# A change to a kernel

A Trainium2 kernel in raw Bass. Each change is traced through the code before it is run; then its result is given, and at the end why.

## The inputs

From the reference program:

~~~python
D_MODEL = 1024
BATCH = 1
SEQ = 256
DEPTH = 2
N_MIXERS = 4
PLE_DIM = 256
ALPHA = (2 * DEPTH) ** 0.25
BETA_INIT = (8 * DEPTH) ** -0.25
LN_EPS = 1e-5
GM_CHUNK = 128
GM_WIDTH = 2 * D_MODEL
GM_GROUPS = 8
FOX_HEADS = 16
FOX_HEAD_DIM = D_MODEL // FOX_HEADS
FOX_BLOCK = 128
GDN_HEADS = 8
GDN_DK = 128
GDN_DV = 128
GDN_CONV = 4
GDN_CHUNK = 64
SSD_INNER = 2 * D_MODEL
SSD_HEAD_DIM = 64
SSD_HEADS = SSD_INNER // SSD_HEAD_DIM
SSD_GROUPS = 4
SSD_STATE = 128
SSD_CONV = 4
SSD_CHUNK = 64
D_FF = 3584
N_EXPERTS = 8
TOP_K = 2
N_LAYERS_PER_MIXER = tuple((DEPTH - m + N_MIXERS - 1) // N_MIXERS for m in range(N_MIXERS))
N_DENSE = (DEPTH + 1) // 2
N_MOE = DEPTH // 2
kernel_name = "hybrid_interleaved_gmlp_fox_gdn_ssd_moe"
~~~

The reference program's inputs, by name, type and shape:

~~~text
x: float32 [1, 256, 1024]
p: float32 [2, 1, 256, 256]
ln_g: float32 [2, 2, 1024]
ln_b: float32 [2, 2, 1024]
gm_w_in: float32 [1, 1024, 4096]
gm_b_in: float32 [1, 4096]
gm_ln_g: float32 [1, 2048]
gm_ln_b: float32 [1, 2048]
gm_w_s: float32 [1, 8, 128, 128]
gm_b_s: float32 [1, 8, 128]
gm_w_out: float32 [1, 2048, 1024]
fox_w_in: float32 [1, 1024, 3088]
fox_b_f: float32 [1, 16]
fox_w_out: float32 [1, 1024, 1024]
gdn_w_in: float32 [0, 1024, 4112]
gdn_conv_w: float32 [0, 4, 3072]
gdn_a_log: float32 [0, 8]
gdn_dt_bias: float32 [0, 8]
gdn_norm_g: float32 [0, 128]
gdn_w_out: float32 [0, 1024, 1024]
ssd_w_in: float32 [0, 1024, 5152]
ssd_conv_w: float32 [0, 4, 3072]
ssd_conv_b: float32 [0, 3072]
ssd_dt_bias: float32 [0, 32]
ssd_a_log: float32 [0, 32]
ssd_d: float32 [0, 32]
ssd_norm_g: float32 [0, 2048]
ssd_w_out: float32 [0, 2048, 1024]
ffn_w_gate: float32 [1, 1024, 3584]
ffn_w_up: float32 [1, 1024, 3584]
ffn_w_down: float32 [1, 3584, 1024]
moe_w_router: float32 [1, 1024, 8]
moe_w_gate: float32 [1, 8, 1024, 3584]
moe_w_up: float32 [1, 8, 1024, 3584]
moe_w_down: float32 [1, 8, 3584, 1024]
ple_w_gate: float32 [2, 1024, 1024]
ple_b_gate: float32 [2, 1024]
ple_w_proj: float32 [2, 256, 1024]
~~~

## The kernel

This version passes the check below. Parts that the changes do not touch are left out, as marked.

~~~python
from contextlib import ExitStack
import concourse.bass as bass
from concourse import mybir
F32 = mybir.dt.float32
F32R = mybir.dt.float32r
BF16 = mybir.dt.bfloat16
I32 = mybir.dt.int32
ALU = mybir.AluOpType
ACT = mybir.ActivationFunctionType
AX = mybir.AxisListType.X
P = 128
W = 512
RAW = 6
SPL = 3
RING = 16
PANEL = 1792
CAP = 96
G3 = 32
FEW = 2
CUT = 64
LN_EPS = 1e-5
def build_trunk(nc, x, p, ln_g, ln_b, gm_w_in, gm_b_in, gm_ln_g, gm_ln_b, gm_w_s, gm_b_s, gm_w_out,
                fox_w_in, fox_b_f, fox_w_out, ffn_w_gate, ffn_w_up, ffn_w_down,
                moe_w_router, moe_w_gate, moe_w_up, moe_w_down, ple_w_gate, ple_b_gate, ple_w_proj, out):
    _, S, D = x.shape
    DEPTH = p.shape[0]
    PD = p.shape[3]
    T = S // P
    KD = D // P
    GW = gm_w_out.shape[1]
    GG = gm_w_s.shape[1]
    GC = GW // GG
    H = fox_b_f.shape[1]
    DH = D // H
    FA = DH + 2
    F = ffn_w_down.shape[1]
    NE = moe_w_router.shape[2]
# ... lines 38 to 42 left out
    N_GIN = 2 * GW // W
# ... lines 44 to 53 left out
    NPAN = F // PANEL
    QTR = PANEL // 4
    CH = PANEL // P
    SLOT = PANEL
    X_BLK = 24
    N_RING = NE * NPAN * X_BLK
    CYC = N_RING // RING
    ROUNDS = -(-S // CAP)
    NQ = CAP * 4
    assert N_RING % RING == 0 and F % PANEL == 0 and QTR == CH * G3 and RING * SLOT == (RAW + 2 * SPL + 2) * 4 * W
    assert ROUNDS * CAP >= S and CAP == 3 * G3
    BIG = NE - FEW
    assert CUT == 2 * G3
    def cut_to(e):
        return CUT if e >= BIG else CAP
# ... lines 69 to 95 stand in the diff
        return (6, 7) if narrow(b) else (6, 7, 0)
# ... lines 97 to 99 left out
    GATE_BANKS = (2, 3, 5, 4)
# ... lines 101 to 103 left out
    ROWS = BIG * CAP + FEW * CUT
# ... lines 105 to 109 left out
    cursor = [base]
    def at(name, shape, dt, offset=None):
        size = 4
        for n in shape[1:]:
            size *= n
        if offset is None:
            offset = cursor[0]
            cursor[0] += (size + 31) // 32 * 32
        return nc.alloc_sbuf_tensor_at(name, shape, dt, offset=offset), offset + (size + 31) // 32 * 32
# ... lines 119 to 122 left out
    ring, _ = at("ring", [P, RING, SLOT], F32, ring_at)
    raw_at = cursor[0]
    raw = keep("raw", [P, RAW, 4, W])
# ... lines 126 to 131 stand in the diff
    par_b = keep("par_b", [P, 4, D])
    xl, _ = at("xl", [P, T, D], F32R, par_b_at)
    par_a = cursor[0]
    b_in, end_a = at("b_in", [P, 2 * GW], F32)
    ln0, _ = at("ln0", [P, 4, D], F32, par_a)
    oth, nxt = at("oth", [P, KD // 2, S], F32R, par_a)
    otl, nxt = at("otl", [P, KD // 2, S], F32R, nxt)
    pn1, nxt = at("pn1", [P, T, PD], F32, nxt)
    pth1, nxt = at("pth1", [P, PD // P, S], F32R, nxt)
# ... lines 141 to 147 stand in the diff
    nxt = max(nxt, e_nxt)
# ... lines 149 to 155 stand in the diff
    iota_at = cursor[0]
    iota_i = keep("iota_i", [P, P], I32)
    iota = keep("iota", [P, P])
# ... lines 159 to 161 left out
    upper_b, nxt = at("upper_b", [P, P], BF16, mask_at)
    ones_b, _ = at("ones_b", [P, P], BF16, mask_at + 2 * P)
# ... lines 164 to 204 left out
    slots_e, w_nxt = at("slots_e", [P, T, NE], F32, w_nxt)
# ... lines 206 to 215 left out
    slots = keep("slots", [P, T, ROUNDS * NE])
# ... lines 217 to 226 left out
    u, nxt = at("u", [P, T, GW], F32, ph)
    v, nxt = at("v", [P, T, GW], F32, nxt)
    ws_raw, _ = at("ws_raw", [P, GG, P], F32, ph)
    ws_t, end = at("ws_t", [P, GG, P], F32, nxt)
    acc, nxt = at("acc", [P, T, D], F32, ph)
    xh, _ = at("xh", [P, T, D], F32R, ph)
    bth, nxt = at("bth", [P, 4, S], F32R, nxt)
    btl, nxt = at("btl", [P, 4, S], F32R, nxt)
    ptl1, _ = at("ptl1", [P, PD // P, S], F32R, nxt + 4 * W)
    sg, nxt = at("sg", [P, T, W], F32, nxt)
    hb, nxt = at("hb", [P, T, W], F32, nxt)
    per_layer = nxt
    spare, _ = at("spare", [P, 2, 4, W], F32R, ph + 4 * T * D)
    assert ph + 4 * T * D + 4 * 8 * W == per_layer
    end = max(end, nxt)
    xt, nxt = at("xt", [P, 2, KD, NQ], F32, ph + 4 * T * D)
    rows_in, _ = at("rows_in", [P, 3, D], F32, ph + 4 * T * D)
# ... lines 244 to 248 left out
    pn0, nxt = at("pn0", [P, T, PD], F32, per_layer)
    pth, nxt = at("pth", [P, PD // P, S], F32R, nxt)
    ptl, nxt = at("ptl", [P, PD // P, S], F32R, nxt)
    turned_hb, _ = at("turned_hb", [P, 4, S], F32, nxt)
    bth2, half_pp = at("bth2", [P, 4, S], F32R, nxt)
    btl2, _ = at("btl2", [P, 4, S], F32R, half_pp)
    pp0, nxt = at("pp0", [P, T, D], F32, nxt)
    end = max(end, nxt)
    sig = acc
    q_nat, nxt = at("q_nat", [P, T, H, FA], F32, ph)
    k_nat, nxt = at("k_nat", [P, T, H, FA], F32, nxt)
    v_nat, nxt = at("v_nat", [P, T, D], F32, nxt)
    qk_t, nxt = at("qk_t", [P, 2, 2 * S], F32, nxt)
    prob, nxt = at("prob", [P, 3, 3 * P], F32, nxt)
    prob_t, nxt = at("prob_t", [P, 2, 3 * P], F32, nxt)
# ... lines 264 to 268 left out
    ps = [nc.alloc_psum_tensor(f"ps{i}", [P, W], F32) for i in range(8)]
# ... lines 270 to 272 left out
    raw_landed2 = [sem(f"raw_landed2_{i}") for i in range(4)]
    streams = [dict(hi=sem(f"hi_split{i}"), lo=sem(f"lo_split{i}"), used=sem(f"used{i}"),
                    tp=sem(f"tp_filled{i}"), tp_hi=sem(f"tp_hi{i}"), tp_lo=sem(f"tp_lo{i}"),
                    var=sem(f"ln_var{i}"), std=sem(f"ln_std{i}"), h=sem(f"h_ready{i}"),
                    gb=sem(f"gate_biased{i}"), gs=sem(f"gate_sigmoid{i}"))
               for i in range(2)]
# ... lines 279 to 346 left out
    xh_ready = sem("xh_ready")
    xl_ready = sem("xl_ready")
# ... lines 349 to 351 left out
    every_ready = sem("every_ready")
    gx_full = sem("gx_full")
    gx_act = sem("gx_act")
    gx_dve = sem("gx_dve")
# ... lines 356 to 369 left out
    last_gate = sem("last_gate")
    proj_copied = sem("proj_copied")
# ... lines 372 to 385 left out
    NB = NE * NPAN
# ... lines 387 to 404 left out
    block = whole.enter_context(nc.Block())
# ... lines 406 to 416 left out
        for i, nb in enumerate(GIN_ORDER):
# ... lines 418 to 433 left out
        def block_loads(first, g0, gate, up, j, skip=0):
# ... lines 435 to 441 left out
        def swiglu_loads(first, g0, gate, up, down, headed=False):
# ... lines 443 to 454 left out
        for nb in range(2):
            for half in range(2):
                load(cols(ple_w_gate[0], nb * W, half))
        for nb in range(N_FIN):
# ... lines 459 to 526 left out
    def _(pool):
        step = [0]
# ... lines 529 to 576 left out
        def norms(dst, layer, s):
            for n in range(2):
                bcast(dst[:, 2 * n, :], ln_g[layer, n], s)
                bcast(dst[:, 2 * n + 1, :], ln_b[layer, n], s)
        pool.wait_ge(gm_biased, 2 * N_GIN)
# ... lines 582 to 591 stand in the diff
        pool.dma_start(pn1[:, :, :], p[1, 0].rearrange("(m p) n -> p m n", p=P)).then_inc(pn_landed[1], 16)
# ... lines 593 to 597 left out
        def gather_rows(first, rows):
            for i in range(2 * T):
                if i == 3:
                    pool.wait_ge(rows_added, first + 1)
# ... lines 602 to 609 left out
        with pool.If(pool.value_load(cnt_i[0:1, 0:1], min_val=0, max_val=S + CAP - CUT) > CAP):
            pool.wait_ge(rows_ready, 2)
# ... lines 612 to 619 stand in the diff
        def round_hi(g, times=1):
            slot, ss = g % RAW, g % SPL
            act.wait_ge(raw_landed[slot], 16 * (g // RAW + 1))
            if g >= SPL:
                act.wait_ge(s0["used"], g - SPL + 1)
            nc.scalar.copy(split[:, ss, 0], raw[:, slot]).then_inc(s0["hi"], times)
        def gate_hi(n):
            act.wait_ge(raw_landed2[n], 16)
# ... lines 628 to 634 left out
        def tp_hi(dst, n=W, which=0):
            st = streams[which]
# ... lines 637 to 640 left out
        def stream_t(dst, q, m):
            return dst[:, 4 * q:4 * q + 4, m * P:(m + 1) * P]
        def ln_sqrt(k, which=0, m=slice(None)):
            act.wait_ge(streams[which]["var"], k)
            nc.scalar.activation(std[:, m], var[:, m], ACT.Sqrt).then_inc(streams[which]["std"], 1)
        def stream_hi(which=0):
# ... lines 647 to 649 left out
        def norm_sqrt(k, m, which=0):
            ln_sqrt((0 if which else 1 + (k - 1) * T) + m + 1, which, slice(m, m + 1))
        def tile_hi(m, which=0):
            for q in range(2):
                tp_hi(stream_t(hth, q, m), W, which)
# ... lines 655 to 742 left out
        def ple(g0, ready, last):
            st = streams[0]
            for nb in range(2):
# ... lines 746 to 749 left out
                for m in range(T):
                    act.wait_ge(st["gb"], nb * T + m + 1)
                    part = sig[:, m, nb * W:(nb + 1) * W]
# ... lines 753 to 758 stand in the diff
                for nb in range(2):
                    pieces = 2 if nb == 1 and m == T - 1 else 1
                    for i in range(pieces):
                        act.wait_ge(st["gb"], 2 * m + nb + i + 1)
                        part = sig[:, m, nb * W + i * (W // pieces):nb * W + (i + 1) * (W // pieces)]
                        nc.scalar.activation(part, part, ACT.Sigmoid).then_inc(st["gs"], 1)
# ... lines 765 to 773 left out
        def small_out(times, bank, n, tok=slice(0, S)):
# ... lines 775 to 780 left out
        def fin_out(i):
            act.wait_ge(s0["used"], G_FIN + 2 * i + 2)
            what, half = FIN_COLS[i] // 2, FIN_COLS[i] % 2
            for m in range(T):
                bank = ps[((i + 1) % 2 * 2 if i < 3 else 0) + m]
                if what < 2:
                    dst = (q_nat, k_nat)[what][:, m, half * (H // 2):(half + 1) * (H // 2), 0:DH]
# ... lines 788 to 850 left out
        nc.scalar.copy(xh[:, 0, :], h[:, 0, :]).then_inc(xh_ready, 1)
        tile_hi(1)
        act.wait_ge(s0["h"], H_NORM3 + 2 * T)
# ... lines 854 to 868 stand in the diff
        def store(e, ready, reuse, copied, row):
            b = FINISHED.index(e) % 2
# ... lines 871 to 873 left out
            if e >= BIG:
                nc.scalar.copy(y_out[:, b, 0:W], ps[5][:, :]).then_inc(y_copied, 2)
# ... lines 876 to 880 left out
            nc.scalar.copy(y_out[:, b, 0:W], ps[2][:, :]).then_inc(y_copied, 1)
            nc.scalar.copy(y_out[:, b, W:W + 2 * P], ps[3][:, 0:2 * P]).then_inc(y_copied, 1)
            act.wait_ge(y_copied, copied)
            act.dma_start(table[bass.ds(row, CAP), 0:3 * 2 * P], y_out[0:CAP, b, :]).then_inc(y_stored[b], 16)
            act.dma_start(table[bass.ds(row, CAP), 3 * 2 * P:D].rearrange("(g p) n -> p g n", g=3),
# ... lines 886 to 892 stand in the diff
                if b or r is not None:
                    act.wait_ge(bt_ready, hid0 + b)
                banks = gate_banks(b)
# ... lines 896 to 905 stand in the diff
                    done = ORDER[b - 1][0]
                    n = FINISHED.index(done)
                    store(done, used0 + (G_MOE + down_at(b - 1) + 8),
                          None if r is None and n < 2 else store0 + 32 * (n // 2),
                          copy0 + 2 * (n + 1), row0 + (1 + first_row(done)))
# ... lines 911 to 917 stand in the diff
        most = act.value_load(cnt_i[0:1, 0:1], min_val=0, max_val=S + CAP - CUT)
        experts(None, range(NB - 1))
        with act.If(most > CAP):
            experts(None, [NB - 1])
            act.wait_ge(rows_added, 2 * T)
            with act.Fori(1, ROUNDS) as r:
                store(NE - 1, act.snap(G_MOE + r * N_RING), act.snap(r * (32 * NE // 2) - 32), act.snap(r * (2 * NE)),
                      act.snap(r * ROWS - (CUT - 1)))
                for b in range(2):
# ... lines 927 to 933 stand in the diff
            for m in range(T):
                nc.scalar.mul(acc[:, m, :], h[:, m, :], ALPHA).then_inc(acc_init, 1)
        with act.If(most <= CAP):
# ... lines 937 to 950 stand in the diff
        s0 = streams[0]
        step = [0, 0]
        def seq(ins, which=0):
            s = (dve_step, dve_step2)[which]
            step[which] += 1
            ins.then_inc(s, 1)
            dve.wait_ge(s, step[which])
        def rest_lo(g, times=1):
            slot, ss = g % RAW, g % SPL
# ... lines 960 to 967 left out
        def tp_lo(dst, hi, n=W, which=0):
            st = streams[which]
# ... lines 970 to 974 left out
        def stream_t(dst, q, m):
            return dst[:, 4 * q:4 * q + 4, m * P:(m + 1) * P]
        def stream_lo(q, m, which=0):
            tp_lo(stream_t(htl, q, m), stream_t(hth, q, m), W, which)
        def ln_var(n_stats, which=0):
# ... lines 980 to 983 left out
        def ln_rstd(k, which=0, m=slice(None)):
# ... lines 985 to 990 left out
        def centre(t, m, part, gain, which=0):
# ... lines 992 to 996 left out
        def acc_stats(m, half, which=0):
# ... lines 998 to 1006 stand in the diff
# ... lines 1007 to 1014 left out
                nc.vector.tensor_scalar(var[:, m:m + 1], mv[:, m, 1:2], LN_EPS, None, ALU.add)\
                    .then_inc(streams[which]["var"], 1)
                if m == T - 1 and meanwhile is not None:
                    meanwhile(1)
                for half in range(2):
                    part = slice(half * W, (half + 1) * W)
                    seq(centre(acc, m, part, par[:, 2 * n, part]), which)
# ... lines 1022 to 1029 stand in the diff
                    dve.wait_ge(s0["used"], g_end)
# ... lines 1031 to 1198 left out
        def ple(g0, pp, last):
            st = streams[0]
            for nb in range(2):
# ... lines 1202 to 1206 left out
                dve.wait_ge(st["used"], g0 + 2 + 2 * nb)
                for m in range(T):
                    nc.vector.tensor_tensor(sig[:, m, part], ps[2 * (1 - nb) + m][:, :], ple_b[:, 0, part], ALU.add)\
                        .then_inc(st["gb"], 1)
                for m in range(T):
                    dve.wait_ge(st["gs"], nb * T + m + 1)
                    seq(nc.vector.tensor_tensor(sig[:, m, part], sig[:, m, part], pp[:, m, part], ALU.mult))
                    nc.vector.tensor_tensor(h[:, m, part], h[:, m, part], sig[:, m, part], ALU.add)\
# ... lines 1215 to 1224 stand in the diff
                    for i in range(pieces):
                        part = slice(nb * W + i * n, nb * W + (i + 1) * n)
                        nc.vector.tensor_tensor(sig[:, m, part], ps[GATE_BANKS[2 * m + nb]][:, i * n:(i + 1) * n],
                                                ple_b[:, 1, part], ALU.add).then_inc(st["gb"], 1)
                    for i in range(pieces):
                        part = slice(nb * W + i * n, nb * W + (i + 1) * n)
                        dve.wait_ge(st["gs"], 2 * m + nb + i + 1)
                        seq(nc.vector.tensor_tensor(sig[:, m, part], sig[:, m, part], pp1[:, m, part], ALU.mult), 1)
                        nc.vector.tensor_tensor(h[:, m, part], h[:, m, part], sig[:, m, part], ALU.add)\
                            .then_inc(st["h"], 1)
        def gate_rest(i):
            rest_lo(G_PLE + 1 + i)
# ... lines 1237 to 1318 left out
        def select(e):
# ... lines 1320 to 1337 stand in the diff
                .then_inc(xl_ready, 1)
# ... lines 1339 to 1351 left out
        def wide(t):
            return t.rearrange("p (m a) -> p m a", a=1).broadcast_to([P, T, NE])
        seq(nc.vector.tensor_tensor(member[:, :, :], eqk[:, :, :], wide(two8[:, :, 1]), ALU.is_ge))
        nc.vector.tensor_tensor(gap[:, :], top8[:, :, 1], top8[:, :, 0], ALU.subtract).then_inc(gap_ready, 1)
# ... lines 1356 to 1362 stand in the diff
        def square(t, of_row):
# ... lines 1364 to 1370 left out
        def by_place(dst, src):
            for m in range(T):
# ... lines 1373 to 1378 stand in the diff
            nc.vector.tensor_copy(expert_i[:, :], expert_f[:, :]).then_inc(placed, 1)
# ... lines 1380 to 1407 left out
        def rows_to_gather():
            for e in range(NE):
# ... lines 1410 to 1425 stand in the diff
                                                  op0=ALU.mult, op1=ALU.add)
# ... lines 1427 to 1433 left out
                                           in1=acc[:, m, :], op0=ALU.mult, op1=ALU.add).then_inc(rows_added, 1)
# ... lines 1435 to 1441 stand in the diff
                for q, bank in enumerate(banks):
                    last = q == len(banks) - 1
                    dve.wait_ge(e_silu, silu0 + (3 * b + (3 if last else q + 1)))
                    ins = nc.vector.tensor_tensor(m_sg[:, q, :], ps[bank][:, 0:QTR], m_sg[:, q, :], ALU.mult)
                    if last:
                        ins.then_inc(e_hid, 1)
# ... lines 1448 to 1451 left out
            def turn_hidden(b):
                dve.wait_ge(e_hid, hid0 + (b + 1))
                if 0 < b < NB - 1:
                    dve.wait_ge(s0["used"], used0 + (G_MOE + down_at(b - 1) + 8))
# ... lines 1456 to 1461 left out
                last.then_inc(bt_ready, 1)
# ... lines 1463 to 1472 stand in the diff
                    select(slice(e, e + 1) if r is None else bass.ds(dve.snap(r * NE + e), 1))
# ... lines 1474 to 1481 stand in the diff
        dve.wait_ge(route_ready, 1)
        most = dve.value_load(cnt_i[0:1, 0:1], min_val=0, max_val=S + CAP - CUT)
        experts(None, range(NB - 1))
        with dve.If(most > CAP):
            experts(None, [NB - 1])
# ... lines 1487 to 1495 stand in the diff
            for r in range(1, ROUNDS):
                for a, z in ((0, BIG), (BIG, NE)):
# ... lines 1498 to 1519 left out
    def _(pe):
        s0 = streams[0]
        def mm(o, a, b, start, stop):
            return nc.tensor.matmul(o, a, b, start=start, stop=stop)
# ... lines 1524 to 1529 left out
        def turn(srcs, which=0):
# ... lines 1531 to 1538 left out
        def turned(which=0):
# ... lines 1540 to 1542 left out
        def cols_granules(g, banks, st=s0, g_of=None, fresh=None, between=None):
# ... lines 1544 to 1556 left out
        def cols_by_tile(g, banks, fresh, between=None):
# ... lines 1558 to 1572 left out
        def rows_granule(g, ah, al, k0, first, final, banks=(0, 1, 2, 3)):
# ... lines 1574 to 1611 left out
        def keep_busy(bank, n, wide=False):
            a, b = (ident, ident) if wide else (ident_b, ones_b)
            for _ in range(n):
                mm(ps[bank][:, 0:P], a[:, :], b[:, :], True, True)
# ... lines 1616 to 1672 left out
        def turn_half(q, which=0):
# ... lines 1674 to 1677 left out
        def turn_tile(m, which=0, between=None):
            for q in range(2):
                n_h[0] += 1
                if q and between is not None:
                    between()
                pe.wait_ge(streams[which]["h"], n_h[0])
                turn(quarter(h, m, q), which)
# ... lines 1685 to 1687 left out
        def down(gv, gs, n0, between=None):
# ... lines 1689 to 1709 left out
        def dense_block(j, gj, between=None):
# ... lines 1711 to 1723 left out
        for m in range(T):
            pe.wait_ge(s0["tp_lo"], nt[0] - T + m + 1)
            tok = slice(m * P, (m + 1) * P)
            for i in range(2):
# ... lines 1728 to 1730 left out
                for kk in range(2):
                    if i:
                        pe.wait_ge(s0["lo"] if kk else down_lo, gd + 1 if kk else 1)
# ... lines 1734 to 1739 left out
        def ple(g0, fresh, between):
# ... lines 1741 to 1764 stand in the diff
        rows_granule(G_PLE, pth, ptl, 0, True, True, banks=(4, 5, 0, 1))
# ... lines 1766 to 1768 left out
        def small(bank, n, wsh, wsl, fresh, tiles=range(T)):
            for m in tiles:
                tok = slice(m * P, (m + 1) * P)
# ... lines 1772 to 1779 left out
        def small_turn(bank, n, times, tiles=range(T)):
# ... lines 1781 to 1930 left out
        pe.wait_ge(proj_copied, 3 * T)
        small(4, NE, wrh, wrl, fresh, (1,))
        small_turn(5, NE, 3, (1,)).then_inc(lg_full, 1)
        keep_busy(7, 26)
        pe.wait_ge(mem_ready, T)
# ... lines 1936 to 1974 stand in the diff
            def gate_up(b):
                e = ORDER[b][0]
                for which, banks in enumerate((gate_banks(b), up_banks(b))):
                    for k in range(KD):
                        slot = landed(gu_at(b) + which * KD + k)
                        for q, bank in enumerate(banks):
                            if which == 1 and k == 0 and bank in gate_banks(b):
                                pe.wait_ge(e_silu, silu0 + (3 * b + gate_banks(b).index(bank) + 1))
                            for t in range(4):
                                if narrow(b):
# ... lines 1985 to 1992 stand in the diff
                pe.wait_ge(bt_ready, hid0 + (b + 1))
                j = ORDER[b][1]
                bt = m_bt_last if b == NB - 1 else m_bt
                got = 0
                first = down_at(b) % RING
                for c in range(CH):
# ... lines 1999 to 2007 left out
                    else:
                        for t, q, n in PIECES:
                            grp, n0 = (t, q) if t < 3 else (q, 3)
# ... lines 2011 to 2016 left out
            def select_turn():
                pe.wait_ge(sel_ready, sel0 + 1)
                for m in range(T):
                    last = nc.tensor.transpose(ps[4][0:CAP, m * P:(m + 1) * P], sel[:, m, :], ident[:, :])
                last.then_inc(st_full, 1)
# ... lines 2022 to 2038 stand in the diff
                    e, j = ORDER[b - 1]
                    if j == 0 and e not in (0, BIG):
                        pe.wait_ge(y_copied, copy0 + 2 * (FINISHED.index(e - 1) + 1))
# ... lines 2042 to 2044 left out
        def last_stage(sel_done):
            for m in range(T):
                for half in range(2):
                    if m == 0:
                        pe.wait_ge((last_low, last_high)[half], 1)
                        pe.wait_ge(st_copied, sel_done)
# ... lines 2051 to 2061 stand in the diff
        with pe.If(most <= CAP):
            last_stage(1)
# ... lines 2064 to 2070 stand in the diff
_INS = ["x", "p", "ln_g", "ln_b", "gm_w_in", "gm_b_in", "gm_ln_g", "gm_ln_b", "gm_w_s", "gm_b_s", "gm_w_out",
        "fox_w_in", "fox_b_f", "fox_w_out", "ffn_w_gate", "ffn_w_up", "ffn_w_down",
        "moe_w_router", "moe_w_gate", "moe_w_up", "moe_w_down", "ple_w_gate", "ple_b_gate", "ple_w_proj"]
def kernel(**inputs):
# ... lines 2075 to 2080 left out
    for name in _INS:
        a = _np.ascontiguousarray(inputs[name])
        arrays[f"in_{name}_dram"] = a
        args.append(nc.dram_tensor(f"in_{name}_dram", a.shape, _mybir.dt.from_np(a.dtype), kind="ExternalInput").ap())
    shape = _np.shape(inputs["x"])
    args.append(nc.dram_tensor("out_dram", shape, _mybir.dt.float32, kind="ExternalOutput").ap())
# ... lines 2087 to 2089 left out
~~~

## The check

Each version is built for the chip and then run in the instruction-level simulator with its race detector on. The run must end, and the outputs must be finite and agree with the reference within bounds. A version can fail by a data race, a semaphore race, a deadlock, NaN or inf, wrong values, a read of memory that it has not written, or a refusal by the build. The simulator fills memory that was never written with NaN and refuses most reads of bytes that still belong to an earlier tile.

## Change 1, to the kernel above

~~~diff
--- before.py
+++ after.py
@@ -69,27 +69,22 @@
     def first_row(e):
         return e * CAP if e < BIG else BIG * CAP + (e - BIG) * CUT
     def block_order():
-        wide = [(e, j) for e in range(1, BIG) for j in range(NPAN)]
-        few = [(e, j) for e in range(BIG, NE) for j in range(NPAN)]
-        between = len(few) - NPAN
-        order = [(0, j) for j in range(NPAN)]
-        for i, block in enumerate(wide):
-            order.append(block)
-            for k in range(between):
-                if (k + 1) * len(wide) // (between + 1) == i + 1:
-                    order.append(few[k])
-        return order + few[between:]
+        order = [(e, j) for e in range(BIG) for j in range(NPAN)]
+        order.insert(1, (BIG, 0))
+        order.insert(6, (BIG, 1))
+        return order + [(NE - 1, j) for j in range(NPAN)]
     ORDER = block_order()
     FINISHED = [e for e, j in ORDER if j == NPAN - 1]
-    assert len(ORDER) == NE * NPAN and FINISHED[-1] == NE - 1
+    assert FEW == 2 and NPAN == 2 and len(ORDER) == NE * NPAN and FINISHED[-1] == NE - 1
     def narrow(b):
         return ORDER[b][0] >= BIG
     def block_before(b):
         same = [a for a in range(b) if narrow(a) == narrow(b)]
         return same[-1] if same else None
-    FIRST_BANKS = (3, 5)
-    REST_BANKS = (2, 3, 5)
-    NGX = 2 + 2 * KD
+    GX_BANK = (0, 1, 4, 6, 7, 0, 1, 4, 3, 5, 2, 3, 5, 2, 3, 5)
+    XT_AT = (0, 2, 3, 4, 5, 6, 1, 7)
+    EXPERTS_AT = (((0, 0, 1), (1, BIG, 1), (2, 1, 2)), ((0, 3, 3), (3, NE - 1, 1)))
+    HALF_1 = 1
     def gate_banks(b):
         return (0, 1) if narrow(b) else (0, 1, 4)
     def up_banks(b):
@@ -126,6 +121,7 @@
     split = keep("split", [P, SPL, 2, 4, W], F32R)
     split1, _ = at("split1", [P, SPL + 1, 2, 4, W], F32R, raw_at + (RAW - 2) * 4 * 4 * W)
     hth_at = cursor[0]
+    ht, _ = at("ht", [P, KD, S], F32, hth_at)
     hth = keep("hth", [P, KD, S], F32R)
     htl = keep("htl", [P, KD, S], F32R)
     par_b_at = cursor[0]
@@ -141,7 +137,7 @@
     assert nxt <= end_a
     pp1, nxt = at("pp1", [P, T, D], F32, par_a)
     zeros, nxt = at("zeros", [P, W // 2], F32, nxt)
-    every, e_nxt = at("every", [P, T, NE, CAP], F32R, nxt)
+    every0, e_nxt = at("every0", [P, T, 4, CAP], F32R, nxt)
     sel, nxt = at("sel", [P, T, CAP], F32, nxt)
     sel_t, nxt = at("sel_t", [P, S], F32, nxt)
     m_bt, nxt = at("m_bt", [P, 3, CH, G3], F32, nxt)
@@ -149,7 +145,11 @@
     assert nxt <= end_a
     y_out, _ = at("y_out", [P, 2, 3 * 2 * P], F32, par_b_at)
     table = nc.dram_tensor("expert_rows", (TABLE + 1, D), F32)
+    ple_b_at = cursor[0]
     ple_b = keep("ple_b", [P, DEPTH, D])
+    every1, e_nxt = at("every1", [P, T, 4, CAP], F32R, ple_b_at)
+    assert e_nxt <= ple_b_at + 4 * D
+    every = (every0, every1)
     ident = keep("ident", [P, P])
     upper = keep("upper", [P, P])
     ones = keep("ones", [P, P])
@@ -582,10 +582,6 @@
         norms(ln0, 0, ln0_landed)
         pool.wait_ge(mixed, 2 * T * 2)
         norms(par_b, 1, ln1_landed)
-        def gate_rest(n):
-            pool.wait_ge(streams[1]["hi"], n + 1)
-            pool.tensor_tensor(split1[:, n, 1], raw[:, n], split1[:, n, 0].bitcast(F32), ALU.subtract)\
-                .then_inc(streams[1]["lo"], 1)
         pool.wait_ge(streams[0]["used"], G_FFN)
         pool.dma_start(pn0[:, :, :], p[0, 0].rearrange("(m p) n -> p m n", p=P)).then_inc(pn_landed[0], 16)
         pool.wait_ge(streams[0]["h"], 4 * T)
@@ -612,8 +608,6 @@
             for b in range(2):
                 pool.wait_ge(y_stored[b], 32 * (4 * ROUNDS - b))
             gather_rows(2 * T, 1 + TABLE - CUT)
-        for n in range(4):
-            gate_rest(n)
     @block.scalar
     def _(act):
         s0 = streams[0]
@@ -753,6 +747,11 @@
                     nc.scalar.activation(part, part, ACT.Sigmoid).then_inc(st["gs"], 1)
                 for m in range(T):
                     tp_hi(stream_t(hth, nb, m))
+        def last_tile(m, dst):
+            for q in range(2):
+                act.wait_ge(streams[1]["tp"], 2 * m + q + 1)
+                nc.scalar.copy(stream_t(dst, q, m), ps[6 + q][:, :].rearrange("p (c t) -> p c t", t=P))\
+                    .then_inc(streams[1]["tp_hi"], 1)
         def last_ple():
             st = streams[1]
             for m in range(T):
@@ -854,15 +853,11 @@
         nc.scalar.copy(xh[:, 1, :], h[:, 1, :]).then_inc(xh_ready, 1)
         small_out(3, 4, NE, slice(P, S))
         projected(G_PROJ, pp1, (4, 5, 0, 1), range(T, 2 * T))
-        def first_gathered(done):
-            act.wait_ge(gx_full, done * NGX + 1)
-            nc.scalar.copy(xt[:, 0, 0:4, 0:CAP], ps[FIRST_BANKS[0]][:, 0:4 * CAP].rearrange("p (k s) -> p k s", k=4))\
-                .then_inc(gx_act, 1)
-        def rest_gathered(full):
-            for n in range(0, 2 * KD, 2):
-                c0 = 0 if n // KD else CAP
-                act.wait_ge(gx_full, full + (2 + n + 1))
-                nc.scalar.copy(xt[:, n // KD, n % KD, c0:NQ], ps[REST_BANKS[n % 3]][:, 0:NQ - c0]).then_inc(gx_act, 1)
+        def gathered(half, full):
+            for k in range(0, KD, 2):
+                n = half * KD + k
+                act.wait_ge(gx_full, full + n + 1)
+                nc.scalar.copy(xt[:, half, k, :], ps[GX_BANK[n]][:, 0:NQ]).then_inc(gx_act, 1)
         def unfold_last():
             act.wait_ge(s0["used"], USED_MOE)
             nc.scalar.copy(y_last[0:CUT, 0:W], ps[5][0:CUT, :]).then_inc(last_low, 1)
@@ -886,7 +881,7 @@
                           y_out[CAP:P, b, :].rearrange("p (g n) -> p g n", g=3)).then_inc(y_stored[b], 16)
         def experts(r, blocks=range(NB)):
             used0, full0, store0, copy0, row0, hid0, gx0 = [0 if r is None else act.snap(r * n)
-                                                            for n in (N_RING, 1, 32 * NE // 2, 2 * NE, ROWS, NB, NGX)]
+                                                            for n in (N_RING, 1, 32 * NE // 2, 2 * NE, ROWS, NB, 2 * KD)]
             for b in blocks:
                 e, j = ORDER[b]
                 act.wait_ge(s0["used"], used0 + (G_MOE + gu_at(b) + KD))
@@ -896,10 +891,10 @@
                 for q, bank in enumerate(banks):
                     nc.scalar.activation(m_sg[:, q, :], ps[bank][:, 0:QTR], ACT.Silu)\
                         .then_inc(e_silu, 4 - len(banks) if q == len(banks) - 1 else 1)
-                if b == 0:
-                    rest_gathered(gx0)
-                if b == 0 and r is None:
-                    act.wait_ge(gx_full, NGX)
+                if b == HALF_1:
+                    gathered(1, gx0)
+                if b == HALF_1 and r is None:
+                    act.wait_ge(gx_full, 2 * KD)
                     for m in range(T):
                         nc.scalar.mul(acc[:, m, :], h[:, m, :], ALPHA).then_inc(acc_init, 1)
                 if b and ORDER[b - 1][1] == NPAN - 1:
@@ -911,7 +906,7 @@
                 if (e, j) == (NE - 1, SEL_J + 1):
                     act.wait_ge(st_full, full0 + 1)
                     nc.scalar.copy(sel_t[0:CUT, :], ps[4][0:CUT, 0:S]).then_inc(st_copied, 1)
-        first_gathered(0)
+        gathered(0, 0)
         act.wait_ge(gap_ready, 1)
         nc.scalar.activation(gap[:, :], gap[:, :], ACT.Exp).then_inc(gap_exp, 1)
         act.wait_ge(route_ready, 1)
@@ -927,7 +922,7 @@
                     act.wait_ge(y_stored[b], act.snap(r * (32 * NE // 2)))
                 for m in range(T):
                     nc.scalar.copy(xh[:, m, :], h[:, m, :]).then_inc(xh_ready, 1)
-                first_gathered(r)
+                gathered(0, act.snap(r * (2 * KD)))
                 experts(r)
             act.wait_ge(s0["used"], USED_ALL)
             act.wait_ge(rows_added, 2 * T)
@@ -937,14 +932,14 @@
             experts(None, [NB - 1])
         nc.scalar.activation(std[:, 0:1], var[:, 0:1], ACT.Sqrt)
         unfold_last()
+        norm_sqrt(1, 0, 1)
         gate_hi(0)
-        norm_sqrt(1, 0, 1)
         gate_hi(1)
+        last_tile(0, ht)
+        norm_sqrt(1, 1, 1)
         gate_hi(2)
-        tile_hi(0, 1)
-        norm_sqrt(1, 1, 1)
+        last_tile(1, hth)
         gate_hi(3)
-        tile_hi(1, 1)
         last_ple()
     @block.vector
     def _(dve):
@@ -998,9 +993,6 @@
             seq(nc.vector.bn_stats(stats[:, m, half, :], acc[:, m, half * W:(half + 1) * W]), which)
         def norm(k, total, par, n, which=0, meanwhile=None):
             for m in range(T):
-                if m > 0 and which == 1:
-                    stream_lo(0, m - 1, which)
-                    stream_lo(1, m - 1, which)
                 total(m, 0)
                 if m > 0 and which == 0:
                     stream_lo(0, m - 1, which)
@@ -1022,8 +1014,9 @@
                     if half == 0:
                         ln_rstd((0 if which else 1 + (k - 1) * T) + m + 1, which, slice(m, m + 1))
                     scale_bias(h, acc, m, part, par[:, 2 * n + 1, part]).then_inc(streams[which]["h"], 1)
-            for q in range(2):
-                stream_lo(q, T - 1, which)
+            if which == 0:
+                for q in range(2):
+                    stream_lo(q, T - 1, which)
         def residual(k, g_end):
             def total(m, half):
                 if m == T - 1 and half == 1:
@@ -1215,10 +1208,22 @@
                         .then_inc(st["h"], 1)
                 for m in range(T):
                     stream_lo(nb, m)
+        def gate_lo(n):
+            dve.wait_ge(streams[1]["hi"], n + 1)
+            nc.vector.tensor_tensor(split1[:, n, 1], raw[:, n], split1[:, n, 0].bitcast(F32), ALU.subtract)\
+                .then_inc(streams[1]["lo"], 1)
         def last_ple():
             st = streams[1]
+            gate_lo(0)
+            for q in range(2):
+                dve.wait_ge(st["tp_hi"], T + q + 1)
+                nc.vector.tensor_tensor(stream_t(htl, q, 1), ps[6 + q][:, :].rearrange("p (c t) -> p c t", t=P),
+                                        stream_t(hth, q, 1).bitcast(F32), ALU.subtract).then_inc(st["tp_lo"], 1)
             for m in range(T):
                 for nb in range(2):
+                    if m == 0:
+                        for n in (1,) if nb == 0 else (2, 3):
+                            gate_lo(n)
                     pieces = 2 if nb == 1 and m == T - 1 else 1
                     n = W // pieces
                     dve.wait_ge(last_gate, 2 * m + nb + 1)
@@ -1320,18 +1325,13 @@
             for m in range(T):
                 ins = nc.vector.tensor_scalar(sel[:, m, :], iota[:, 0:CAP], slots[:, m, e], None, ALU.is_equal)
             ins.then_inc(sel_ready, 1)
-        def select_first(slot):
-            for m in range(T):
-                ins = nc.vector.tensor_scalar(every[:, m, 0, :], iota[:, 0:CAP], slot(m), None, ALU.is_equal)
-            ins.then_inc(every_ready, 1)
-        def select_rest(at_e):
-            for half, first in ((0, 1), (1, 4)):
-                n = 4 * half + 4 - first
+        def select_half(half, at_e):
+            for a, e, n in EXPERTS_AT[half]:
                 for m in range(T):
                     ramp = iota[:, 0:CAP].rearrange("p (a s) -> p a s", a=1).broadcast_to([P, n, CAP])
-                    slot = slots[:, m, at_e(first, n)].rearrange("p (e a) -> p e a", a=1).broadcast_to([P, n, CAP])
-                    ins = nc.vector.tensor_tensor(every[:, m, first:first + n, :], ramp, slot, ALU.is_equal)
-                ins.then_inc(every_ready, 1)
+                    slot = slots[:, m, at_e(e, n)].rearrange("p (e a) -> p e a", a=1).broadcast_to([P, n, CAP])
+                    ins = nc.vector.tensor_tensor(every[half][:, m, a:a + n, :], ramp, slot, ALU.is_equal)
+            ins.then_inc(every_ready, 1)
         def rest_x(first, m):
             dve.wait_ge(xh_ready, first + (m + 1))
             nc.vector.tensor_tensor(xl[:, m, :], h[:, m, :], xh[:, m, :].bitcast(F32), ALU.subtract)\
@@ -1356,7 +1356,6 @@
         dve.wait_ge(rank_full, 1)
         ranks = ps[2][:, 0:T * NE].rearrange("p (m e) -> p m e", e=NE)
         seq(nc.vector.tensor_tensor(slots_e[:, :, :], member[:, :, :], ranks, ALU.mult))
-        select_first(lambda m: slots_e[:, m, 0:1])
         loads = ps[2][:, T * NE:(T + 1) * NE]
         seq(nc.vector.scalar_tensor_tensor(out=load_key[:, :], in0=loads, scalar=16.0, in1=tie[:, :],
                                            op0=ALU.mult, op1=ALU.add))
@@ -1373,6 +1372,8 @@
                 seq(nc.vector.tensor_tensor(picked[:, m, :, :], perm[:, :, :], square(src[:, m, :], False), ALU.mult))
             seq(nc.vector.tensor_reduce(dst, picked[:, :, :, :], AX, ALU.add))
         by_place(slots[:, :, 0:NE], slots_e)
+        for half in range(2):
+            select_half(half, lambda e, n: slice(e, e + n))
         def route_weights():
             seq(nc.vector.tensor_tensor(above[:, :, :], perm[:, :, :], square(number[:, :], False), ALU.mult))
             seq(nc.vector.tensor_reduce(expert_f[:, :], above[:, :, :], AX, ALU.add))
@@ -1410,16 +1411,11 @@
                 seq(nc.vector.tensor_scalar(row_of[:, :, e], slots[:, :, e], float(first_row(e)), None, ALU.add))
             seq(nc.vector.memset(row_of[:, :, NE - 1], 0.0))
             rows_of_tokens(1 + ROWS - CUT)
-        def first_gathered(done):
-            dve.wait_ge(gx_full, done * NGX + 2)
-            nc.vector.tensor_copy(xt[:, 0, 4:8, 0:CAP], ps[FIRST_BANKS[1]][:, 0:4 * CAP].rearrange("p (k s) -> p k s", k=4))\
-                .then_inc(gx_dve, 1)
-        def rest_gathered(full):
-            for n in range(1, 2 * KD, 2):
-                c0 = 0 if n // KD else CAP
-                dve.wait_ge(gx_full, full + (2 + n + 1))
-                nc.vector.tensor_copy(xt[:, n // KD, n % KD, c0:NQ], ps[REST_BANKS[n % 3]][:, 0:NQ - c0])\
-                    .then_inc(gx_dve, 1)
+        def gathered(half, full):
+            for k in range(1, KD, 2):
+                n = half * KD + k
+                dve.wait_ge(gx_full, full + n + 1)
+                nc.vector.tensor_copy(xt[:, half, k, :], ps[GX_BANK[n]][:, 0:NQ]).then_inc(gx_dve, 1)
         def add_weighted(m, half, bank):
             part = acc[:, m, half * W:(half + 1) * W]
             return nc.vector.scalar_tensor_tensor(out=part, in0=ps[bank][:, :], scalar=wcur[:, m:m + 1], in1=part,
@@ -1435,7 +1431,7 @@
         def weights(e):
             nc.vector.tensor_copy(wcur[:, :], comb[:, :, e])
         def experts(r, blocks=range(NB)):
-            used0, silu0, hid0, full0, gx0 = [0 if r is None else dve.snap(r * n) for n in (N_RING, 3 * NB, NB, 1, NGX)]
+            used0, silu0, hid0, full0, gx0 = [0 if r is None else dve.snap(r * n) for n in (N_RING, 3 * NB, NB, 1, 2 * KD)]
             def hidden(b):
                 dve.wait_ge(s0["used"], used0 + (G_MOE + gu_at(b) + 2 * KD))
                 banks = up_banks(b)
@@ -1463,10 +1459,9 @@
             for b in blocks:
                 e, j = ORDER[b]
                 hidden(b)
-                if b == 0:
-                    rest_gathered(gx0)
-                    dve.wait_ge(gx_full, gx0 + NGX)
                 turn_hidden(b)
+                if b == HALF_1:
+                    gathered(1, gx0)
                 if (e, j) == (NE - 1, SEL_J):
                     if r is not None:
                         dve.wait_ge(st_full, full0)
@@ -1474,8 +1469,7 @@
                 if r is None:
                     for i in ADD_AT.get(b, ()):
                         add_rows(i, 0)
-        first_gathered(0)
-        select_rest(lambda e, n: slice(e, e + n))
+        gathered(0, 0)
         route_weights()
         rows_to_gather()
         weights(NE - 1)
@@ -1487,9 +1481,9 @@
             with dve.Fori(1, ROUNDS) as r:
                 for m in range(T):
                     rest_x(dve.snap(r * T), m)
-                select_first(lambda m: slots[:, m, bass.ds(dve.snap(r * NE), 1)])
-                select_rest(lambda e, n: bass.ds(dve.snap(r * NE + e), n))
-                first_gathered(r)
+                for half in range(2):
+                    select_half(half, lambda e, n: bass.ds(dve.snap(r * NE + e), n))
+                gathered(0, dve.snap(r * (2 * KD)))
                 experts(r)
             for e in range(NE):
                 seq(nc.vector.tensor_scalar(row_of[:, :, e], slots[:, :, e], float(first_row(e)), None, ALU.add))
@@ -1741,24 +1735,43 @@
             cols_by_tile(g0, [2, 3], fresh, between)
             pe.wait_ge(proj_copied, 2 * T)
             cols_granules(g0 + 2, [0, 1], between=lambda: turn_half(0))
-        def last_ple(between):
+        def last_turn(m, between=None):
+            for q in range(2):
+                if q and between is not None:
+                    between()
+                pe.wait_ge(streams[1]["h"], 2 * m + q + 1)
+                if m:
+                    pe.wait_ge(streams[1]["tp_hi"], q + 1)
+                for c in range(4):
+                    last = nc.tensor.transpose(ps[6 + q][:, c * P:(c + 1) * P],
+                                               h[:, m, (4 * q + c) * P:(4 * q + c + 1) * P], ident[:, :])
+                last.then_inc(streams[1]["tp"], 1)
+        def last_ple():
             st = streams[1]
-            for m in range(T):
-                tok = slice(m * P, (m + 1) * P)
-                for nb in range(2):
-                    bank = ps[GATE_BANKS[2 * m + nb]]
-                    for k in range(KD):
-                        if nb == 0 and k % 4 == 0:
-                            pe.wait_ge(st["tp_lo"], 2 * m + k // 4 + 1)
-                        if m == 0 and k % 4 == 0:
-                            pe.wait_ge(st["lo"], 2 * nb + k // 4 + 1)
-                        w = split1[:, 2 * nb + k // 4]
-                        mm(bank[:, :], hth[:, k, tok], w[:, 0, k % 4], k == 0, False)
-                        mm(bank[:, :], hth[:, k, tok], w[:, 1, k % 4], False, False)
-                        last = mm(bank[:, :], htl[:, k, tok], w[:, 0, k % 4], False, k == KD - 1)
-                        if m == 0 and nb == 1 and k == 3:
-                            between()
-                    last.then_inc(last_gate, 1)
+            for nb in range(2):
+                bank = ps[GATE_BANKS[nb]]
+                for k in range(KD):
+                    if k % 4 == 0:
+                        if nb == 0:
+                            pe.wait_ge(st["tp_hi"], k // 4 + 1)
+                        pe.wait_ge(raw_landed2[2 * nb + k // 4], 16)
+                    last = mm(bank[:, :], ht[:, k, 0:P], raw[:, 2 * nb + k // 4, k % 4, :], k == 0, k == KD - 1)
+                last.then_inc(last_gate, 1)
+                if nb == 0:
+                    last_turn(1)
+            tok = slice(P, S)
+            for nb in range(2):
+                bank = ps[GATE_BANKS[2 + nb]]
+                for k in range(KD):
+                    if k % 4 == 0:
+                        if nb == 0:
+                            pe.wait_ge(st["tp_lo"], k // 4 + 1)
+                        pe.wait_ge(st["lo"], 2 * nb + k // 4 + 1)
+                    w = split1[:, 2 * nb + k // 4]
+                    mm(bank[:, :], hth[:, k, tok], w[:, 0, k % 4], k == 0, False)
+                    mm(bank[:, :], hth[:, k, tok], w[:, 1, k % 4], False, False)
+                    last = mm(bank[:, :], htl[:, k, tok], w[:, 0, k % 4], False, k == KD - 1)
+                last.then_inc(last_gate, 1)
         fresh = nt[0]
         turn_tile(0)
         pe.wait_ge(part_added, (NJ - 1) * 2 * T + 2)
@@ -1936,39 +1949,26 @@
         prefix(2, NE, member_b, upper_b, ones_b)
         mm(ps[2][:, T * NE:(T + 1) * NE], ones_b[:, :], member_b[:, 0, :], True, False)
         mm(ps[2][:, T * NE:(T + 1) * NE], ones_b[:, :], member_b[:, 1, :], False, True).then_inc(rank_full, 1)
-        def gather_expert_0(x_at, at_e):
-            pe.wait_ge(xh_ready, x_at)
-            pe.wait_ge(xl_ready, x_at)
-            pe.wait_ge(every_ready, at_e)
+        def gather(half, at_e, gx0):
+            pe.wait_ge(every_ready, at_e + half)
             for k in range(KD):
-                o = ps[FIRST_BANKS[k // 4]][:, k % 4 * CAP:(k % 4 + 1) * CAP]
+                n = half * KD + k
+                same = [a for a in range(n) if GX_BANK[a] == GX_BANK[n]]
+                if same:
+                    pe.wait_ge((gx_act, gx_dve)[same[-1] % 2], gx0 + (same[-1] // 2 + 1))
                 for x in (xh, xl):
                     for m in range(T):
-                        last = mm(o, x[:, m, k * P:(k + 1) * P], every[:, m, 0, :], x is xh and m == 0,
+                        one = every[half][:, m, :, :].rearrange("p e s -> p (e s)")
+                        last = mm(ps[GX_BANK[n]][:, 0:NQ], x[:, m, k * P:(k + 1) * P], one, x is xh and m == 0,
                                   x is xl and m == T - 1)
-                if k % 4 == 3:
-                    last.then_inc(gx_full, 1)
-        def gather_rest(at_e, gx0):
-            for n in range(2 * KD):
-                half, k = n // KD, n % KD
-                if k == 0:
-                    pe.wait_ge(every_ready, at_e + (half + 1))
-                if n >= 3:
-                    pe.wait_ge((gx_act, gx_dve)[(n - 3) % 2], gx0 + (2 + (n - 3) // 2))
-                e0 = 4 * half if half else 1
-                o = ps[REST_BANKS[n % 3]][:, 0:(4 * half + 4 - e0) * CAP]
-                for x in (xh, xl):
-                    for m in range(T):
-                        one = every[:, m, e0:4 * half + 4, :].rearrange("p e s -> p (e s)")
-                        last = mm(o, x[:, m, k * P:(k + 1) * P], one, x is xh and m == 0, x is xl and m == T - 1)
                 last.then_inc(gx_full, 1)
         def scatter_last(bank, m, half):
             return mm(ps[bank][:, :], sel_t[0:CUT, m * P:(m + 1) * P], y_last[0:CUT, half * W:(half + 1) * W],
                       True, True)
         def experts(r):
             land0, hid0, copy0, sel0, gx0 = [0 if r is None else pe.snap(r * n)
-                                             for n in (16 * CYC, NB, 2 * NE, 1, 1 + KD)]
-            silu0, at_e = [n if r is None else pe.snap(r * step + n) for step, n in ((3 * NB, 0), (3, 1))]
+                                             for n in (16 * CYC, NB, 2 * NE, 1, KD)]
+            silu0, at_e = [n if r is None else pe.snap(r * step + n) for step, n in ((3 * NB, 0), (2, 1))]
             def landed(n):
                 pe.wait_ge(ring_landed[n % RING], land0 + 16 * (n // RING + 1))
                 return n % RING
@@ -1985,8 +1985,8 @@
                                     grp, quarter = t % 2, t // 2 * 2 + q
                                 else:
                                     grp, quarter = (t, q) if t < 3 else (q, 3)
-                                tok = e % 4 * CAP + grp * G3
-                                last = mm(ps[bank][t * G3:(t + 1) * G3, 0:QTR], xt[:, e // 4, k, tok:tok + G3],
+                                tok = XT_AT[e] % 4 * CAP + grp * G3
+                                last = mm(ps[bank][t * G3:(t + 1) * G3, 0:QTR], xt[:, XT_AT[e] // 4, k, tok:tok + G3],
                                           ring[:, slot, quarter * QTR:(quarter + 1) * QTR], k == 0, k == KD - 1)
                         last.then_inc(s0["used"], 1)
             def down(b):
@@ -2022,17 +2022,18 @@
             for b in range(NB + 1):
                 if b < NB:
                     if b == 0:
-                        pe.wait_ge(gx_act, gx0 + 1)
-                        pe.wait_ge(gx_dve, gx0 + 1)
+                        gather(0, at_e, gx0)
+                        pe.wait_ge(gx_act, gx0 + KD // 2)
+                        pe.wait_ge(gx_dve, gx0 + KD // 2)
                     else:
                         pe.wait_ge(e_hid, hid0 + b)
-                    if b == 1:
-                        pe.wait_ge(gx_act, gx0 + (1 + KD))
-                        pe.wait_ge(gx_dve, gx0 + (1 + KD))
+                    if b == HALF_1 + 1:
+                        pe.wait_ge(gx_act, gx0 + KD)
+                        pe.wait_ge(gx_dve, gx0 + KD)
                     gate_up(b)
-                    if b == 0:
+                    if b == HALF_1:
                         pe.wait_ge(route_ready, 1)
-                        gather_rest(at_e, gx0)
+                        gather(1, at_e, gx0)
                     if ORDER[b] == (NE - 1, SEL_J + 1):
                         select_turn()
                 if b:
@@ -2051,11 +2052,12 @@
                     scatter_last(LAST_BANKS[2 * m + half], m, half).then_inc(last_full, 1)
             n_h[0] = nt[1] = 0
             keep_busy(7, 60)
-            turn_tile(0, 1, lambda: keep_busy(3, 10))
+            last_turn(0, lambda: keep_busy(3, 10))
             keep_busy(3, 4)
-            last_ple(lambda: turn_tile(1, 1))
+            last_ple()
         keep_busy(7, 20)
-        gather_expert_0(T, 1)
+        pe.wait_ge(xh_ready, T)
+        pe.wait_ge(xl_ready, T)
         experts(None)
         pe.wait_ge(route_ready, 1)
         most = pe.value_load(cnt_i[0:1, 0:1], min_val=0, max_val=S + CAP - CUT)
@@ -2064,7 +2066,8 @@
         with pe.If(most > CAP):
             with pe.Fori(1, ROUNDS) as r:
                 pe.wait_ge(y_copied, pe.snap(r * (2 * NE)))
-                gather_expert_0(pe.snap((r + 1) * T), pe.snap(r * 3 + 1))
+                pe.wait_ge(xh_ready, pe.snap((r + 1) * T))
+                pe.wait_ge(xl_ready, pe.snap((r + 1) * T))
                 experts(r)
             last_stage(ROUNDS)
     whole.close()
~~~

### Trace

1. Hunks in order.
- Block order, `GX_BANK`, `XT_AT`, `EXPERTS_AT`, `HALF_1 = 1`: expert sequence, gather banks and `xt` placement.
- `ht` aliases `hth`. `every` splits into `every0` and `every1`, the latter over `ple_b`.
- Pool: `gate_rest` goes.
- Scalar: `last_tile`, `gathered(half, full)`, second half copied at `b == HALF_1`, new tail order.
- Vector: `norm` skips `stream_lo` for `which == 1`; `gate_lo`, `last_ple`, `select_half`, `gathered`. In `experts`, the second gathered half follows `turn_hidden(b)`.
- Tensor: `last_turn`, `last_ple`, `gather`, `XT_AT` reads, `gather(1)` after `gate_up(1)`, full wait at b = 2.

2. Block order with BIG = 6: b0 (0,0), b1 (6,0), b2 (0,1), b3 (1,0), b4 (1,1), b5 (2,0), b6 (6,1), b7 (2,1), b8 (3,0), ..., b13 (5,1), b14 (7,0), b15 (7,1). That is 16 entries, and FINISHED = 0,1,6,2,3,4,5,7. For down of (2,0) the wait is `2 * (1 + 1)` = 4, for (3,0) it is 8, and for (7,0) it is 2·(2+1) = 6, meaning expert 6 was copied out of bank 5. The order assert holds.

3. Does `xt` placement agree? Half 0 holds experts 0, 6, 1, 2 at columns 0, 1, 2, 3; `XT_AT` gives 0→0, 6→1, 1→2, 2→3. Half 1 holds 3, 4, 5, 7 at 4, 5, 6, 7, matching `XT_AT`. The first reader of half 1 is b8, and the tensor queue waits for all copies at b2. Placement is consistent.

4. Space: `every0` and `every1` are each 2·4·96·4 = 3072 bytes. The assert allows 4096 bytes over `ple_b[:, 0]`, so `ple_b[:, 1]`, used by `last_ple`, stays intact. `every0` is smaller than the former 6144 bytes. The first-layer `ple` reads `ple_b[:, 0]` on the vector queue before the selections are built there.

5. Counts for selection: `select_half` raises `every_ready` once per half, so 2 per round; the tensor side uses `at_e` = 1 and waits 1 then 2, stepping 2 per round. `gx_full` gains 8 per half, 16 per round, and `gx_act` and `gx_dve` gain 4 per half, 8 per round, which matches `pe.snap(r * KD)`. `every_ready` arithmetic closes.

6. Gather half 0 uses banks 0,1,4,6,7,0,1,4. n = 5 waits on n = 0, giving `gx_act` 1; n = 6 waits on n = 1, giving `gx_dve` 1; n = 7 waits on n = 2, giving `gx_act` 2. Scalar copies n = 0,2,4,6 and vector copies n = 1,3,5,7, so the chain advances. Before `gate_up(0)` the tensor queue waits 4 on each. Could bank 0 or 1 still be read by scalar's `projected(G_PROJ, pp1, (4, 5, 0, 1), ...)`? The printed tensor wait is `proj_copied` at 3·T, and whether the last pair is ordered depends on lines left out. This stays open as a possibility.

7. Gather half 1 on the tensor queue. At b = 1: `pe.wait_ge(e_hid, hid0 + 1)`, `gate_up(1)`, `route_ready`, `gather(1, at_e, gx0)`, and only then `if b:` with `down(0)`. Banks for n = 8..15 are 3,5,2,3,5,2,3,5.
- n = 8, 9, 10 have no predecessor in those banks.
- n = 11 (bank 3): predecessor 8, `gx_act` ≥ 5.
- n = 12 (bank 5): predecessor 9, odd, `gx_dve` ≥ 9//2 + 1 = 5.
- n = 13: predecessor 10, `gx_act` ≥ 6. n = 14: predecessor 11, `gx_dve` ≥ 6. n = 15: predecessor 12, `gx_act` ≥ 7.

8. Who brings `gx_dve` from 4 to 5? Only `gathered(1, gx0)` on the vector queue. Its place at b = 1 is `hidden(1)`, `turn_hidden(1)`, then `if b == HALF_1: gathered(1, gx0)`. `hidden(1)` waits for `used` through `gu_at(1) + 2 * KD`, met by `gate_up(1)`, which precedes the gather, and for the activations, which scalar issues before its own `gathered(1, gx0)`. It completes.

9. `turn_hidden(1)` then runs `dve.wait_ge(e_hid, hid0 + 2)`, met by `hidden(1)`, and `if 0 < b < NB - 1: dve.wait_ge(s0["used"], used0 + (G_MOE + down_at(b - 1) + 8))`. With b = 1 the condition is true, so it waits until all 8 granules of `down(0)` are used. The single `m_bt` buffer explains this wait.

10. Could that count be met before `down(0)`? The definition of `down_at` is left out. Scalar's `store` takes the same value `G_MOE + down_at(b - 1) + 8` as its sign that the down product can be read, so it stands for the end of that down. By tensor order, `gate_up(0)` gives 16, `gate_up(1)` 32, `down(0)` 40. If down's granules are numbered in that order, the target is G_MOE + 40 while `used` stands at G_MOE + 32. The gather itself raises `gx_full`, not `used`.

11. Closing the circle: vector waits for `down(0)`; `down(0)` sits behind the gather on the in-order tensor queue; the gather at n = 12 waits for `gx_dve` ≥ 5; that increment sits behind vector's wait. The Trainium skill (PSUM page) says matmuls start and complete in program order and the vector queue is strict FIFO, so neither can step over. Scalar can copy n = 8 and n = 10, then waits for `gx_full` of n = 12, and cannot help. The old code copied the remaining gathers at b = 0 before `turn_hidden(0)`, where `0 < b` is false, so no such edge existed.

12. A second weakness at the same spot: `down(0)` writes banks 2 and 3 for expert 0, while the copies of n = 13 and n = 14 are awaited only at b = 2. Among the printed lines `bt_ready` ≥ 1 comes from `turn_hidden(0)`, which precedes them. This would be a bank hazard, but the tensor queue never gets there.

13. Tail: `last_turn(1)` waits `tp_hi` per bank before reusing banks 6 and 7. Vector reads them after `tp_hi` T + q + 1, and `tp_lo` gates the htl matmuls. `ht` for tile 0 is written as F32 columns 0..127 and `hth` as columns 128..255 of the same buffer, disjoint. `gate_lo` order 0, 1, then 2, 3 matches the `lo` counts. The tile-0 path reads `raw` directly after `raw_landed2`. No earlier obstacle appears here.

14. Weighing: the circular wait in steps 7 to 11 happens on every schedule in the first pass over the experts, ahead of the hazard in step 12. The open bank 0/1 question in step 6 would be met earlier, but it rests on unseen lines. The forecast is that the run stops with tensor, vector and scalar waiting on each other at block 1.

Verdict before the run: it deadlocks (chance of passing: 5 in 100).

### Result

The version failed with a data race.

~~~text
PsumBankConflict: PSUM bank conflict (core 0): PE WRITE(ps0) and the earlier Activation READ(ps0) both use PSUM bank 0, partitions 0-31, and nothing orders them: the earlier instruction is Activation instruction #254 and engine PE is only synchronized with Activation instructions through #253.
Prior Instruction I-5864 : ACT TensorCopy wait:S[used0]>=88 out=[dt.float32@pp1_65_set+1024:[[2048, 128], [1, 512]]] in=[dt.float32@ps0_set:[[512, 128], [1, 512]]]  update:S[proj_copied]++1
Current Instruction I-10985 :  PE Matmult wait:S[every_ready]>=1 out=[dt.float32@ps0_set:[[512, 128], [1, 384]]] in=[dt.float32r@every0_67_set:[[768, 128], [1, 384]], dt.float32r@xh_143_set:[[2048, 128], [1, 128]]] start_tensor_calc=True stop_tensor_calc=False tile_size=(128, 128) tile_position=(0, 0) 
~~~

## Trying a fix

Step 6's open question is this fault: Activation #254 reads `ps0` for `pp1`, and PE is synchronized only through #253. `proj_copied` likely ends at 4·T. The gather needs that count, which also frees bank 1. `HALF_1 = 0` mends steps 7 to 12: no down precedes those copies.

~~~diff
--- before.py
+++ after.py
@@ -85,5 +85,5 @@
     XT_AT = (0, 2, 3, 4, 5, 6, 1, 7)
     EXPERTS_AT = (((0, 0, 1), (1, BIG, 1), (2, 1, 2)), ((0, 3, 3), (3, NE - 1, 1)))
-    HALF_1 = 1
+    HALF_1 = 0
     def gate_banks(b):
         return (0, 1) if narrow(b) else (0, 1, 4)
@@ -2059,4 +2059,5 @@
         pe.wait_ge(xh_ready, T)
         pe.wait_ge(xl_ready, T)
+        pe.wait_ge(proj_copied, 4 * T)
         experts(None)
         pe.wait_ge(route_ready, 1)
~~~

The scalar queue issues both projection copies before `gathered(0, 0)`, so the new wait can be met and orders banks 0 and 1. At block 0 `turn_hidden` skips its wait on a down, and tensor awaits every gather copy before `down(0)`. The risks are the count 4·T, which rests on a left-out helper, and the rewritten tail, which no run has reached. Both look sound, so a pass is the likelier outcome. Chance of passing: 80 in 100.

The patched version passed the check.

The run confirms an order for banks 0 and 1, and that a final count of 4·T, which the try took from left-out lines, is reached; the patched version was not run on a chip. The wait cures the race. `HALF_1 = 0` had no run alone, so steps 7 to 12 stay unproven. It gives up holding the second gather until block 1; `gathered(1, gx0)` ahead of `turn_hidden(b)`, with the full waits before `down(0)`, would keep that.

## Why change 1 failed

The rule, from the message and the Trainium skill (PSUM page), is that two engines on one bank and quadrant need an order. The old kernel first gathered into banks 3 and 5. It then waited `gx_act`, raised by a scalar copy behind `projected`, before touching banks 0 and 1.

A chip could be harmed too: it does not arbitrate, and an overlap raises `PSUM_COLLISION` and gives wrong data. Whether the timings would overlap was not run.

The trace in hindsight. Step 6 fell short. It named the right pair, banks 0 and 1 against `projected`, then wrote that the order "depends on lines left out", and step 14 ranked it below the deadlock for that reason. Step 14's forecast did not hold: the run stopped at the first gather, before block 1. The printed lines point to the answer: `pe.wait_ge(proj_copied, 3 * T)` is 6 of a likely 8, and on the scalar queue `small_out(3, 4, NE, slice(P, S))` and both `xh` copies precede `projected`. The waits ahead of the new gather therefore cover none of its reads.

Steps 7 to 11 recount correctly: n = 12 needs `gx_dve` 5, which sits behind `turn_hidden(1)`. That deadlock is likely, given the left-out `down_at`, but not run, since the race stopped the version first. The patched version lacks it: with `HALF_1 = 0` the copies follow `turn_hidden(0)`, where `0 < b` is false. It also lacks step 12's hazard, because the full `gx_act` and `gx_dve` waits now stand at b = 1, ahead of `down(0)`.

To carry over. When a matmul is moved ahead of a wait or onto other PSUM banks, find the last read or write of each new bank by another engine and compare the semaphore count it raises with what the tensor queue has awaited. The moved-over wait may have covered earlier reads on the same in-order queue.
